# A change to a kernel

A Trainium2 kernel in raw Bass. Each change is traced through the code before it is run; then its result is given, and at the end why.

## The inputs

From the reference program:

~~~python
D_MODEL = 1024
BATCH = 1
SEQ = 512
DEPTH = 2
HEAD_DIM = 64
Q_BLOCK = 128
ROPE_THETA = 10000.0
NORM_EPS = 1e-6
A_HEADS = 4
A_V_DIM = 2 * HEAD_DIM
B_HEADS = 8
B_PATTERNS = ((128, 1), (512, 4), (2048, 16))
C_HEADS = 4
C_NOPE_DIM = 64
C_ROPE_DIM = 32
C_V_DIM = 128
C_Q_RANK = 384
C_KV_RANK = 256
D_HEADS = 4
D_HEAD_DIM = 128
MIX_WIDTH = A_HEADS * A_V_DIM + B_HEADS * HEAD_DIM
EVEN_WIDTHS = (A_HEADS * 2 * HEAD_DIM, A_HEADS * 2 * HEAD_DIM, A_HEADS * A_V_DIM,
               B_HEADS * HEAD_DIM, B_HEADS * HEAD_DIM, B_HEADS * HEAD_DIM)
ODD_WIDTHS = (C_Q_RANK, C_KV_RANK, C_ROPE_DIM,
              D_HEADS * D_HEAD_DIM, D_HEADS * D_HEAD_DIM, D_HEADS * D_HEAD_DIM)
EVEN_IN = 3072
ODD_IN = 2208
D_FF = 2816
CONV_WIDTH = 3
N_EVEN = (DEPTH + 1) // 2
N_ODD = DEPTH // 2
kernel_name = "hybrid_diff_dilated_mla_stickbreak_trunk"
_drawn_inputs = setup_inputs
def setup_inputs(seed: int = 0) -> dict:
    key = jax.random.key(seed)
    ks = iter(jax.random.split(key, 32))
    def dense(shape, fan_in):
        return jax.random.normal(next(ks), shape, jnp.float32) * (fan_in ** -0.5)
    def gain(shape):
        return 1.0 + 0.02 * jax.random.normal(next(ks), shape, jnp.float32)
    def small(shape, std):
        return std * jax.random.normal(next(ks), shape, jnp.float32)
    return {
        "x": jax.random.normal(next(ks), (BATCH, SEQ, D_MODEL), jnp.float32),
        "mix_norm_g": gain((DEPTH, D_MODEL)),
        "ffn_norm_g": gain((DEPTH, D_MODEL)),
        "final_norm_g": gain((D_MODEL,)),
        "ab_w_in": dense((N_EVEN, D_MODEL, EVEN_IN), D_MODEL),
        "a_lambda_q1": small((N_EVEN, HEAD_DIM), 0.1),
        "a_lambda_k1": small((N_EVEN, HEAD_DIM), 0.1),
        "a_lambda_q2": small((N_EVEN, HEAD_DIM), 0.1),
        "a_lambda_k2": small((N_EVEN, HEAD_DIM), 0.1),
        "a_subln_g": gain((N_EVEN, A_V_DIM)),
        "ab_w_out": dense((N_EVEN, MIX_WIDTH, D_MODEL), MIX_WIDTH),
        "cd_w_in": dense((N_ODD, D_MODEL, ODD_IN), D_MODEL),
        "c_q_norm_g": gain((N_ODD, C_Q_RANK)),
        "c_w_uq": dense((N_ODD, C_Q_RANK, C_HEADS * (C_NOPE_DIM + C_ROPE_DIM)), C_Q_RANK),
        "c_kv_norm_g": gain((N_ODD, C_KV_RANK)),
        "c_w_ukv": dense((N_ODD, C_KV_RANK, C_HEADS * (C_NOPE_DIM + C_V_DIM)), C_KV_RANK),
        "cd_w_out": dense((N_ODD, MIX_WIDTH, D_MODEL), MIX_WIDTH),
        "ffn_w_up": dense((DEPTH, D_MODEL, 2 * D_FF), D_MODEL),
        "ffn_conv_w": dense((DEPTH, CONV_WIDTH, D_FF), CONV_WIDTH),
        "ffn_conv_b": small((DEPTH, D_FF), 0.01),
        "ffn_w_down": dense((DEPTH, D_FF, D_MODEL), D_FF),
    }
def setup_inputs(seed=0):
    import zlib
    import numpy as np
    out = dict(_drawn_inputs(seed))
    spreads = {}
    factors = {'ffn_norm_g': 2.963,
     'final_norm_g': 2.995,
     'a_lambda_q1': 8.0,
     'a_subln_g': 4.072,
     'c_q_norm_g': 8.0,
     'c_kv_norm_g': 8.0,
     'ffn_conv_b': 8.0}
    for name, (base, spread) in spreads.items():
        noise = np.random.default_rng([zlib.crc32(name.encode()), seed]).standard_normal(out[name].shape)
        drawn = base * np.exp(spread * noise) if base else spread * noise
        out[name] = __import__('jax').numpy.asarray(drawn.astype(out[name].dtype))
    for name, factor in factors.items():
        out[name] = (out[name] * factor).astype(out[name].dtype)
    return out
~~~

## The kernel

This version passes the check below. Parts that the changes do not touch are left out, as marked.

~~~python
import math
from contextlib import ExitStack
import concourse.bass as bass
from concourse import mybir
SEQ, DM, DFF = 512, 1024, 2816
NT = SEQ // 128
KT = DM // 128
FT = DFF // 128
UNIT = 2048
LO_COLS = 512
IN_COLS = 4 * 384
EPS = 1e-6
# ... lines 13 to 30 left out
def trunk_program(nc, x_in, weights, consts, masks, vectors, gains, out):
    f32, f32r, bf16 = mybir.dt.float32, mybir.dt.float32r, mybir.dt.bfloat16
    ACT, ALU, AX = mybir.ActivationFunctionType, mybir.AluOpType, mybir.AxisListType
    ds = bass.ds
    n_tiles = W_ALL
    with ExitStack() as ctx:
# ... lines 37 to 41 left out
        hT_hi = sb("hT_hi", [128, KT, SEQ], f32r)
        hT_lo = sb("hT_lo", [128, KT, SEQ], f32r)
# ... lines 44 to 78 left out
        sub_gain = sb("sub_gain", [128, 128])
# ... lines 80 to 84 left out
        rstd = sb("rstd", [128, 16])
# ... lines 86 to 114 left out
        src_ready = sem("src_ready")
        turned, turn_hi, turn_lo = sem("turned"), sem("turn_hi"), sem("turn_lo")
# ... lines 117 to 135 left out
        class Own:
# ... lines 137 to 146 left out
            def loop(self, i, turns, marks):
                start, self.shift = self.n, i * marks
                def end():
                    assert self.n - start == marks, self.n - start
                    self.n, self.shift = start + turns * marks, 0
# ... lines 152 to 169 left out
        def latents_ending(n):
            return [(kind, t) for kind, t, parts in D_FILL.get(n, ()) if 1 in parts]
# ... lines 172 to 174 left out
        def c_fill(what):
            kind, t = what
            return (t, t, 0, 384) if kind == "q" else (4 + t, t, 384, 672)
# ... lines 178 to 183 left out
        def _(sp):
# ... lines 185 to 198 left out
            with sp.Fori(1, n_tiles // 2) as j:
                for slot in range(2):
                    sp.wait_ge(w_lo_ready, 2 * j + slot - 1)
                    sp.dma_start(w_raw[:, slot, :].unsqueeze(1),
                                 weights[ds(2 * j + slot, 1), :, :].rearrange("m p n -> p m n"))\
# ... lines 204 to 207 left out
            for t in range(NT):
                sp.wait_ge(front_scaled, t + 1)
                sp.wait_ge(src_ready, 5 * NT + t + 1)
# ... lines 211 to 213 left out
        def _(pool):
# ... lines 215 to 235 left out
            def rope_tile(g, t):
                pool.wait_ge(part_sum, 4 * g + (t + 1))
                src = y[:, t, ds(384 * g, 256)].rearrange("p (m d) -> p m d", m=4)
                t1, t2 = (tmp[:, j, 256 * (t % 2):256 * (t % 2) + 256].rearrange("p (m d) -> p m d", m=4) for j in range(2))
                cos, sin = (tab[:, t, :].unsqueeze(1).broadcast_to([128, 4, 64]) for tab in (cos64, sin64))
# ... lines 241 to 245 left out
                k1, k2 = (tt[:, 2:4, :].unsqueeze(2).broadcast_to([128, 2, 2, 64]) for tt in (t1, t2))
# ... lines 247 to 270 left out
            kr4 = kr.unsqueeze(2)
            t1 = c_tmp[:, 0, 0:128].rearrange("p (t d) -> p t d", t=NT).unsqueeze(2)
            t2 = c_tmp[:, 1, 0:128].rearrange("p (t d) -> p t d", t=NT).unsqueeze(2)
            c4, s4 = cos32.unsqueeze(2), sin32.unsqueeze(2)
# ... lines 275 to 280 left out
            for t in range(NT):
# ... lines 282 to 284 left out
                c4, s4 = (tab[:, t, :].unsqueeze(1).broadcast_to([128, 4, 32]) for tab in (cos32, sin32))
# ... lines 286 to 292 left out
        def _(sc):
# ... lines 294 to 333 left out
            turns = [0]
            def turn_tile(t):
                for g in range(2):
                    b = 2 * t + g
                    sc.wait_ge(turned, 8 * turns[0] + b + 1)
                    sc.activation(hT_hi[:, 4 * g:4 * g + 4, t * 128:(t + 1) * 128],
                                  ps[:, b, :].rearrange("p (j n) -> p j n", j=4), ACT.Copy).then_inc(turn_hi, 1)
            def turn():
                for t in range(NT):
                    turn_tile(t)
                turns[0] += 1
            def norm(k, n):
# ... lines 346 to 360 left out
                turn_tile(3)
                turns[0] += 1
            def half_high(count, bank, place, t):
                sc.wait_ge(half_turned, count)
                sc.activation(hT_hi[:, place:place + 4, t * 128:(t + 1) * 128],
                              ps[:, bank, :].rearrange("p (j n) -> p j n", j=4), ACT.Copy).then_inc(half_hi, 1)
            def late_half(l):
                n0, place = (W_OUT1, 0) if l else (W_OUT0, 4)
                for t in range(NT):
                    if t == 3:
                        sc.wait_ge(mm_done, 4 * (n0 + 2))
                        split_hi((n0 + 1) % 2, (n0 + 1) // 2 + 2)
                    half_high(8 * l + 5 + t, t, place, t)
            def head_highs(g):
                for m in range(2):
                    rows = slice(64 * m, 64 * m + 64)
                    sc.wait_ge(qk_turned, 3 * g + 2 * m + 1)
                    sc.activation(q_split[rows, m, :], ps[rows, 2, :], ACT.Copy, scale=0.125).then_inc(head_high, 1)
                    sc.wait_ge(qk_turned, 3 * g + 2 + m)
                    sc.activation(k_high[:, m, :], ps[:, m, :], ACT.Copy).then_inc(head_high, 1)
            def copy_low(g, u, bank):
                sc.wait_ge(mm_done, 8 * g + (u + 1))
                sc.activation(y[:, u, ds(384 * g, 384)], ps[:, bank, 0:384], ACT.Copy).then_inc(part_low, 1)
            def exp_unit(kind, g, k):
                i, m, w = unit(k)
                sc.wait_ge(max_ready, 8 * g + k + 1)
                if k >= 2:
                    sc.wait_ge(pT_ready, 8 * g + k - 1)
                if kind == "B":
                    sc.activation(probs[:, m, 0:w], ps[:, m, 0:w], ACT.Exp, bias=neg_max[:, k:k + 1])\
                      .then_inc(exp_ready, 1)
                else:
                    sc.activation(probs[:, m, 0:w], ps[:, m, 0:w], ACT.Exp, bias=neg_max[:, k:k + 1],
                                  accum_out=den[:, k:k + 1]).then_inc(exp_ready, 1)
            def copy_turned(g, k):
                i, m, w = unit(k)
                sc.wait_ge(pT_ready, 8 * g + k + 1)
                if k >= 2:
                    sc.wait_ge(pv_ready, 8 * g + k - 1)
                sc.activation(probsT[:, m, 0:w], ps[:, 2 + m, 0:w], ACT.Copy).then_inc(pT_copied, 1)
            def attention_ab(kind, g, more):
                for k in range(9):
                    if k == 0 and more:
# ... lines 404 to 409 stand in the diff
                        copy_low(g + 1, 2, 4)
# ... lines 411 to 417 stand in the diff
                        split_after(W_OUT0)
                    if k == 7 and more == "last":
                        half_high(1, 4, 0, 0)
                        half_high(2, 5, 0, 1)
                if more == "last":
                    half_high(3, 4, 0, 2)
                    half_high(4, 5, 0, 3)
                elif more:
                    copy_low(g + 2, 0, 4)
                if more:
                    head_highs(g + 1)
                    sc.wait_ge(mm_done, 8 * g + 16)
                    split_hi(1, g + 3, UNIT if more == "last" else IN_COLS)
            def attention_c(h, g):
                for s in range(2):
                    sc.wait_ge(qk_turned, 24 + 4 * (g - 8) + 2 * s + 1)
                    sc.activation(qk[0:96, s, :], ps[0:96, 4 + 2 * s, :], ACT.Copy, scale=96 ** -0.5)\
                      .then_inc(qT_ready, 1)
                for k in range(9):
                    if k < 8:
                        exp_unit("C", g, k)
                    if EARLY_FILL[g].get(k - 1) == 3:
                        split_after(W_OUT1)
                    if k >= 1:
                        copy_turned(g, k - 1)
            def mlp(l, n0):
                n1 = n0 + FT
                def pair(i, before_last_split=None):
                    for s in range(2):
                        sc.wait_ge(mm_done, 8 * i + 4 * n0 + 2 * s + 2)
                        col = V_CONV + l * FT * 4 + 4 * s
                        sc.activation(qk[:, s, :], ps[:, s, :], ACT.Identity,
                                      scale=vec[:, ds(8 * i + (col + 2), 1)],
                                      bias=vec[:, ds(8 * i + (col + 3), 1)]).then_inc(conv_started[l], 1)
                    split_after_in_loop(i, n0)
                    for s in range(2):
                        sc.wait_ge(conv_done[l], 2 * i + s + 1)
                        sc.activation(qk[:, 2 + s, :], qk[:, s, :], ACT.Silu).then_inc(silu_ready[l], 1)
                    if before_last_split:
                        before_last_split()
                    split_after_in_loop(i, n0 + 1)
                    sc.wait_ge(silu_ready[l], 2 * i + 2)
                def first_highs():
# ... lines 461 to 467 left out
                def halves(u0, kt, slot, count=4):
                    sc.activation(hT_hi[:, 4 * slot + u0:4 * slot + u0 + count, :], act[:, ds(kt, count), :], ACT.Copy)\
# ... lines 470 to 504 left out
            turns[0] += 1
# ... lines 506 to 511 left out
            copy_low(1, 0, 3)
            sc.wait_ge(lam_dots, 1)
            sc.activation(lam_s[:, 2:4], lam_s[:, 0:2], ACT.Exp).then_inc(lam_exps, 1)
            with sc.Fori(0, 4) as g:
                attention_ab("A", g, "loop")
            for g, more in ((4, "first"), (5, "next"), (6, "last"), (7, "")):
                attention_ab("B", g, more)
# ... lines 519 to 610 left out
            for t in range(NT):
# ... lines 612 to 620 left out
                sc.activation(final[:, t, 0:512], final[:, t, 0:512], ACT.Copy, scale=rstd[:, t:t + 1])\
                  .then_inc(front_scaled, 1)
        @block.vector
        def _(ve):
# ... lines 625 to 627 left out
            turns = [0]
# ... lines 629 to 635 left out
            def rsqrt(a, b):
                ve.wait_ge(sd_ready, roots[0])
                cols = slice(a, b)
                own.link(ve.reciprocal(rstd[:, cols], sd[:, cols]))
                own.link(ve.tensor_tensor(rs_a[:, cols], rstd[:, cols], rstd[:, cols], ALU.mult))
                own.link(ve.scalar_tensor_tensor(rs_a[:, cols], rs_a[:, cols], -0.5, var[:, cols], ALU.mult, ALU.mult))
                own.link(ve.scalar_tensor_tensor(rstd[:, cols], rs_a[:, cols], 1.5, rstd[:, cols], ALU.add, ALU.mult))
            def refine(a, b):
                ve.wait_ge(sd_ready, roots[0])
                cols = slice(a, b)
                own.link(ve.tensor_tensor(rs_a[:, cols], sd[:, cols], sd[:, cols], ALU.mult))
                own.link(ve.scalar_tensor_tensor(rs_a[:, cols], rs_a[:, cols], -0.5, var[:, cols], ALU.mult, ALU.mult))
                own.link(ve.scalar_tensor_tensor(rstd[:, cols], rs_a[:, cols], 1.5, sd[:, cols], ALU.add, ALU.mult))
# ... lines 649 to 652 left out
            def lows(b):
                t, g = b // 2, b % 2
                ve.wait_ge(turn_hi, 8 * turns[0] + b + 1)
                hi = hT_hi[:, 4 * g:4 * g + 4, t * 128:(t + 1) * 128]
                ve.tensor_tensor(hT_lo[:, 4 * g:4 * g + 4, t * 128:(t + 1) * 128],
                                 ps[:, b, :].rearrange("p (j n) -> p j n", j=4), hi.bitcast(f32),
                                 ALU.subtract).then_inc(turn_lo, 1)
# ... lines 660 to 666 left out
            def scale_x(k, t, dst):
                if dst is xn and t >= 2:
                    ve.wait_ge(turned, 8 * turns[0] + 2 * (t - 1))
                ve.scalar_tensor_tensor(xn[:, t % 2, :] if dst is xn else dst[:, t, :], x[:, t, :],
                                        rstd[:, t:t + 1], gain[:, :], ALU.mult, ALU.mult).then_inc(src_ready, 1)
# ... lines 672 to 674 left out
            def norm(k, n):
# ... lines 676 to 700 left out
                turns[0] += 1
# ... lines 702 to 713 left out
            def add_part(g, u):
                ve.wait_ge(mm_done, 8 * g + (u + 1))
                ve.wait_ge(part_low, 4 * (g - 1) + (u - 3))
                dst = y[:, u - 4, ds(384 * g, 384)]
                ve.tensor_tensor(dst, dst, ps[:, 4 + u % 2, 0:384], ALU.add).then_inc(part_sum, 1)
# ... lines 719 to 722 left out
                                 ps[:, bank, :].rearrange("p (j n) -> p j n", j=4), hi.bitcast(f32),
                                 ALU.subtract).then_inc(half_lo, 1)
            def add_early(n0, f, bank=None):
                c, t = f // 4, f % 4
                ve.wait_ge(mm_done, 4 * n0 + f + 1)
                xs = x[:, t, 512 * c:512 * c + 512]
                ve.tensor_tensor(xs, xs, ps[:, bank or 4 + f % 2, :], ALU.add).then_inc(early_added, 1)
            def late_half(l):
                for t in range(NT):
                    if t == 3:
                        add_early(W_OUT1 if l else W_OUT0, 7)
                    half_low(8 * l + 5 + t, t, 0 if l else 4, t)
            def max_unit(g, k):
                i, m, w = unit(k)
                ve.wait_ge(scores_ready, 8 * g + k + 1)
                ve.tensor_reduce(neg_max[:, k:k + 1], ps[:, m, 0:w], AX.X, ALU.max, negate=True).then_inc(max_ready, 1)
            def weigh_unit(g, k):
                i, m, w = unit(k)
                ve.wait_ge(exp_ready, 8 * g + k + 1)
                ve.scalar_tensor_tensor(probs[:, m, 0:w], probs[:, m, 0:w], 1.0, cmul[:, 512 - w:512],
                                        ALU.mult, ALU.mult, accum_out=den[:, k:k + 1]).then_inc(mult_ready, 1)
            def heads_out(kind, h, g, i):
                bank = ps[:, 6 + i % 2, :]
                ve.wait_ge(pv_ready, 8 * g + 2 * i + 2)
                own.link(ve.reciprocal(rden[:, 2 * i:2 * i + 2], den[:, 2 * i:2 * i + 2]))
                if kind == "A":
                    own.link(ve.tensor_scalar(o_tmp[:, :], bank[:, 128:256], rden[:, 2 * i + 1:2 * i + 2], neg_lam[:, :],
                                              ALU.mult, ALU.mult))
                    o = y[:, i, ds(384 * h, 128)]
                    own.link(ve.scalar_tensor_tensor(o, bank[:, 0:128], rden[:, 2 * i:2 * i + 1],
                                                     o_tmp[:, :], ALU.mult, ALU.add))
                    ve.scalar_tensor_tensor(o_tmp[:, :], o, 1.0, o, ALU.mult, ALU.mult,
                                            accum_out=ss[:, ds(h + 4 * i, 1)]).then_inc(o_ready, 1)
                    ve.wait_ge(o_ready, 4 * g + (i + 1))
                elif kind == "B":
                    ve.tensor_tensor(y[:, i, ds(384 * g, 128)].rearrange("p (m d) -> p m d", m=2),
                                     bank[:, 0:128].rearrange("p (m d) -> p m d", m=2),
                                     rden[:, 2 * i:2 * i + 2].unsqueeze(2).broadcast_to([128, 2, 64]),
                                     ALU.mult).then_inc(o_ready, 1)
                else:
                    ve.tensor_tensor(o_C[:, i, h * 256:(h + 1) * 256].rearrange("p (m d) -> p m d", m=2),
                                     bank[:, 0:256].rearrange("p (m d) -> p m d", m=2),
                                     rden[:, 2 * i:2 * i + 2].unsqueeze(2).broadcast_to([128, 2, 128]),
# ... lines 766 to 780 stand in the diff
                        weigh_unit(g, k)
                    if k == 1:
                        split_lo(2 * g + 3, 1, IN_COLS if more else UNIT)
                    if k == 5 and more:
                        split_lo(2 * g + 4, 0, UNIT if more == "last" else IN_COLS)
                    if k in between:
                        between[k]()
                if more == "last":
                    half_low(3, 4, 0, 2)
# ... lines 790 to 795 stand in the diff
                    ve.wait_ge(qk_turned, 24 + 4 * (g - 8) + 2 * s + 2)
                    ve.tensor_copy(qk[0:96, 2 + s, :], ps[0:96, 5 + 2 * s, :]).then_inc(kT_ready, 1)
                    if s == 0:
                        add_early(W_OUT1, 4 * (g - 8), 2)
                for k in range(11):
                    if k < 8:
                        max_unit(g, k)
                    if k >= 4 and k % 2 == 0:
                        heads_out("C", h, g, (k - 4) // 2)
                    f = EARLY_FILL[g].get(k)
                    if f is not None:
                        add_early(W_OUT1, f)
            def late_first(n, t):
                ve.wait_ge(mm_done, 4 * n + (1, 2, 3, 6)[t])
                part = x[:, t, 0:512]
                ve.tensor_tensor(part, part, ps[:, t, :], ALU.add)
            def mlp(l, n0):
                ve.sem_inc(val_bank_free[l], 2)
                n1 = n0 + FT
                def pair(i, before_values=None):
                    for s in range(2):
                        col = V_CONV + l * FT * 4 + 4 * s
                        ve.wait_ge(conv_started[l], 2 * i + s + 1)
                        own.link(ve.scalar_tensor_tensor(qk[:, s, 1:SEQ], ps[:, s, 0:SEQ - 1],
                                                         vec[:, ds(8 * i + (col + 1), 1)], qk[:, s, 1:SEQ],
                                                         ALU.mult, ALU.add))
                        ve.scalar_tensor_tensor(qk[:, s, 2:SEQ], ps[:, s, 0:SEQ - 2], vec[:, ds(8 * i + col, 1)],
                                                qk[:, s, 2:SEQ], ALU.mult, ALU.add).then_inc(conv_done[l], 1)
                    if before_values:
                        before_values()
                    for s in range(2):
                        ve.wait_ge(silu_ready[l], 2 * i + s + 1)
                        ve.wait_ge(mm_done, 8 * i + 4 * (n0 + 1) + 2 * s + 2)
                        ve.tensor_tensor(act[:, ds(2 * i + s, 1), :], ps[:, 2 + s:3 + s, :], qk[:, 2 + s:3 + s, :],
                                         ALU.mult).then_inc(val_bank_free[l], 1)
                def first_lows():
                    for u in (0, 2):
                        ve.wait_ge(act_hi[l], u + 2)
                        ve.tensor_tensor(first_lo[:, u:u + 2, :], act[:, u:u + 2, :], first_hi[:, u:u + 2, :].bitcast(f32),
                                         ALU.subtract).then_inc(act_lo[l], 2)
                with ve.Fori(0, FT // 2 - 1) as i:
                    end = own.loop(i, FT // 2 - 1, 2)
                    pair(i)
                    end()
                pair(FT // 2 - 1, first_lows)
                def lows_of(done, u0, kt, slot, count=4):
                    ve.wait_ge(act_hi[l], done)
                    places = slice(4 * slot + u0, 4 * slot + u0 + count)
                    ve.tensor_tensor(hT_lo[:, places, :], act[:, ds(kt, count), :], hT_hi[:, places, :].bitcast(f32),
# ... lines 845 to 870 left out
            scale_x(0, 1, xn)
            tile_lows(1)
            tile_variance(0, 2)
            rsqrt(2, 3)
            scale_x(0, 2, xn)
            tile_variance(0, 3)
            rsqrt(3, 4)
            scale_x(0, 3, xn)
            copy_whole(0)
            tile_lows(2)
            tile_lows(3)
            turns[0] += 1
            copy_whole(1)
            ve.wait_ge(ident_loaded, 16)
            own.mark(ve.tensor_copy(ident_bf[:, :], ident))
            ve.wait_ge(cst_loaded, 16)
            ve.wait_ge(mask_loaded, 16)
            ve.tensor_copy(mask_bf[:, :], masks_f32).then_inc(masks_ready, 1)
            ve.wait_ge(vec_loaded, 16)
            for j in range(2):
                a = V_LAM + 128 * j
                own.link(ve.tensor_tensor(o_tmp[:, 64 * j:64 * j + 64], vec[:, a:a + 64], vec[:, a + 64:a + 128], ALU.mult))
            ve.tensor_reduce(lam_s[:, 0:2], o_tmp[:, :].rearrange("p (a n) -> p a n", a=2), AX.X, ALU.add)\
              .then_inc(lam_dots, 1)
            own.mark(ve.tensor_scalar(sub_gain[:, :], vec[:, V_SUB:V_SUB + 128], 1.0 - LAM_INIT, None, ALU.mult))
            def rope(t):
                copy_whole(t)
                ve.wait_ge(turned, 8)
                ve.wait_ge(part_sum, t + 1)
                src = y[:, t, 0:256].rearrange("p (m d) -> p m d", m=4)
                t1, t2 = (xn[:, t - 2, 256 * j:256 * j + 256].rearrange("p (m d) -> p m d", m=4) for j in range(2))
                cos, sin = (tab[:, t, :].unsqueeze(1).broadcast_to([128, 4, 64]) for tab in (cos64, sin64))
                own.mark(ve.tensor_tensor(t1, src, cos, ALU.mult))
                own.mark(ve.tensor_tensor(t2[:, :, 0:32], src[:, :, 32:64], sin[:, :, 0:32], ALU.mult))
                own.link(ve.tensor_tensor(t2[:, :, 32:64], src[:, :, 0:32], sin[:, :, 32:64], ALU.mult))
                ve.tensor_tensor(stage_q(t), t1[:, 0:2, :], t2[:, 0:2, :], ALU.add).then_inc(rope_ready, 1)
                k1, k2 = (tt[:, 2:4, :].unsqueeze(2).broadcast_to([128, 2, 2, 64]) for tt in (t1, t2))
                ve.tensor_tensor(stage_k(t), k1, k2, ALU.add).then_inc(rope_ready, 1)
            rope(2)
            rope(3)
            split_lo(2, 0, IN_COLS)
            head_lows(0)
            ve.wait_ge(lam_exps, 1)
# ... lines 914 to 932 stand in the diff
            norm(1, W_OUT0 + 2)
            mlp(0, W_UP0)
            norm(2, W_DQK - 2)
            def d_key(h):
                ve.wait_ge(mm_done, 4 * ((W_DQK, W_DQK + 1, W_D23, W_D23 + 1)[h]) + 4)
                ve.tensor_copy(dk[:, h, :], ps[:, (1, 3, 5, 5)[h], :]).then_inc(d_k, 1)
            for h in range(2):
                d_key(h)
            for t in range(NT):
                ve.wait_ge(mm_done, 4 * (W_DV + 1) + t + 1)
                ve.tensor_copy(dv[:, t, :], ps[:, 4 + t, :]).then_inc(dv_copied, 1)
            def copy_latent(what):
                j, t, a, b = c_fill(what)
                ve.wait_ge(latent_sum, j + 1)
                ve.tensor_copy(c_tok[:, t, a:b], ps[:, 4 + j % 2, 0:b - a]).then_inc(c_copied, 1)
            def copy_turned(n):
                p, i, m, w = d_unit(n)
                ve.wait_ge(d_turned, n + 1)
                if n >= 2:
                    ve.wait_ge(d_pv, n - 1)
                ve.tensor_copy(probsT[:, m, 0:w], ps[:, 2 + m, 0:w]).then_inc(d_copied, 1)
            def copy_out(n):
                p, i, m, w = d_unit(n)
                ve.wait_ge(d_pv, n + 2)
                ve.tensor_copy(o_D[:, i, 256 * p:256 * p + 256], ps[:, 6 + n // 2 % 2, 0:256]).then_inc(d_out, 1)
            def turned_low(c):
                ve.wait_ge(c_hi, c + 1)
                ve.scalar_tensor_tensor(hT_lo[:, c, :], ps[:, C_BANK[c], :], vec[:, V_CG + c:V_CG + c + 1],
                                        hT_hi[:, c, :].bitcast(f32), ALU.mult, ALU.subtract).then_inc(c_lo, 1)
            for n in range(16):
                p, i, m, w = d_unit(n)
                ve.wait_ge(d_soft, n + 1)
                sp_ = d_sums[:, m, 0:w]
                ve.scalar_tensor_tensor(sp_, ps[:, m, 0:w], 0.0, tmp[:, m, 0:w], ALU.max, ALU.add).then_inc(d_sp, 1)
                ve.wait_ge(d_sp, n + 1)
                own.link(ve.tensor_tensor_scan(sp_[:, ::-1], sp_[:, ::-1], sp_[:, ::-1], 0.0, ALU.add, ALU.max))
                ve.tensor_tensor(sp_, ps[:, m, 0:w], sp_, ALU.subtract).then_inc(d_arg, 1)
                if n in (4, 7):
                    d_key(2 + n // 7)
                for what in latents_ending(n):
                    copy_latent(what)
                if n >= 2:
                    copy_turned(n - 2)
# ... lines 976 to 980 left out
                if n == 14:
                    refine(0, 4)
# ... lines 983 to 993 left out
            for t in range(NT):
                ve.wait_ge(mm_done, 4 * (W_C + 2) + 2 * t + 2)
                ve.tensor_scalar(q_tok[:, t, :], ps[:, UQ_BANK[t], 0:384], rstd[:, t:t + 1], None, ALU.mult)\
                  .then_inc(q_scaled, 1)
                if t == 0:
                    refine(4, 8)
            for t in range(NT):
                ve.wait_ge(mm_done, 4 * W_UKV + t + 1)
                kv = ps[:, UKV_BANK[t]:UKV_BANK[t] + 2, 0:384].rearrange("p c (h d) -> p c h d", h=2)
                ve.tensor_scalar(k_tok[:, t, :].rearrange("p (c h d) -> p c h d", c=2, h=2)[:, :, :, 0:64],
                                 kv[:, :, :, 0:64], rstd[:, 4 + t:5 + t], None, ALU.mult)
                ve.tensor_scalar(v_tok[:, t, :].rearrange("p (c h d) -> p c h d", c=2, h=2),
                                 kv[:, :, :, 64:192], rstd[:, 4 + t:5 + t], None, ALU.mult).then_inc(kv_scaled, 1)
# ... lines 1007 to 1019 left out
            def scale_back(t):
                ve.scalar_tensor_tensor(final[:, t, 512:1024], x[:, t, 512:1024], rstd[:, t:t + 1], gain[:, 512:1024],
                                        ALU.mult, ALU.mult).then_inc(src_ready, 1)
            for t in range(NT):
# ... lines 1024 to 1032 left out
                own.link(ve.reciprocal(rstd[:, at], sd[:, at]))
                own.link(ve.tensor_tensor(rs_a[:, at], rstd[:, at], rstd[:, at], ALU.mult))
                own.link(ve.scalar_tensor_tensor(rs_a[:, at], rs_a[:, at], -0.5, var[:, at], ALU.mult, ALU.mult))
                ve.scalar_tensor_tensor(rstd[:, at], rs_a[:, at], 1.5, rstd[:, at], ALU.add, ALU.mult)\
# ... lines 1037 to 1040 left out
        def _(pe):
            PASSES = ((hT_hi, w_hi), (hT_hi, w_lo), (hT_lo, w_hi))
            BY_UNIT = [(k, m) for k in range(4) for m in range(3)]
            LOW_LAST = [(k, m) for m in (0, 2, 1) for k in range(4)]
            turns = [0]
            def turn_tile(t, source, ready):
                for j in range(KT):
                    if j % 4 == 0:
                        ready(t, j // 4)
                    ins = pe.transpose(ps[:, 2 * t + j // 4, 128 * (j % 4):128 * (j % 4) + 128], source(t, j), ident)
                    if j % 4 == 3:
                        ins.then_inc(turned, 1)
            def turn(source, ready):
                for t in range(NT):
                    turn_tile(t, source, ready)
                turns[0] += 1
            norms = [0]
            def turn_xn(t):
                turn_tile(t, lambda t, j: xn[:, t % 2, j * 128:(j + 1) * 128],
                          lambda t, g: pe.wait_ge(src_ready, src_base() + t + 1) if g == 0 else None)
            def src_base():
                return 4 * norms[0] + (4 if norms[0] else 0)
            def last_two(n, a_part, b_part, b_ready=None, a_bank=4, a_ready=None):
                for step in ("A0", "A1", "A2", "B0", "B1", "A3", "x0", "B2", "x1", "B3"):
                    t = int(step[1])
                    if step[0] == "x":
                        if not final_norm():
                            turn_xn(t)
                        continue
                    k0, first = a_part if step[0] == "A" else b_part
                    if a_ready and step[0] == "A":
                        a_ready(t)
                    slot = (n + (step[0] == "B")) % 2
                    if step == "A0":
                        pe.wait_ge(w_lo_ready, n + 1)
                    if step == "B0":
                        pe.wait_ge(w_hi_ready, n + 2)
                        if b_ready:
                            b_ready()
                    products = LOW_LAST if step == "B0" else BY_UNIT
                    for k, m in products:
                        if step == "B0" and (k, m) == (0, 1):
                            pe.wait_ge(w_lo_ready, n + 2)
                        h, w = PASSES[m]
                        bank = t + (4 if step[0] == "B" else a_bank)
                        ins = pe.matmul(ps[:, bank, :], h[:, k0 + k, t * 128:(t + 1) * 128],
                                        w[:, slot, k * 512:(k + 1) * 512], start=first and (k, m) == products[0],
                                        stop=(step[0] == "B" or a_bank == 0) and (k, m) == products[-1])
                    ins.then_inc(mm_done, 1)
            def final_norm():
                return norms[0] == 4
            def first_tile(tile):
# ... lines 1093 to 1106 stand in the diff
                                        h[:, k, 256 * half:256 * half + 256],
                                        start=(k, m) == products[0], stop=(k, m) == products[-1])
                    if half:
# ... lines 1110 to 1116 stand in the diff
                for t in range(NT):
                    if before:
                        before(t)
                    for k in range(nk):
                        for n, (h, w) in enumerate(PASSES):
                            ins = pe.matmul(ps[:, banks[t], 0:width], h[:, k0 + k, t * 128:(t + 1) * 128],
                                            w[:, slot, k * width:(k + 1) * width],
                                            start=first and k == 0 and n == 0,
                                            stop=last and k == nk - 1 and n == 2)
                    ins.then_inc(mm_done, inc)
            def channels(slot, s, bank, pitch=256):
                for k in range(KT):
                    for n, (h, w) in enumerate(PASSES):
                        ins = pe.matmul(bank, w[:, slot, k * pitch + 128 * s:k * pitch + 128 * s + 128], h[:, k:k + 1, :],
                                        start=k == 0 and n == 0, stop=k == KT - 1 and n == 2)
                ins.then_inc(mm_done, 2)
            def tok_ready(t):
                pe.wait_ge(turn_lo, 8 * (turns[0] - 1) + 2 * t + 2)
            def half_source(l, early):
                if l == 0:
                    j0 = 0 if early else 4
                    return lambda t, j: y[:, t, 384 * (j0 + j):384 * (j0 + j) + 128]
                o = o_D if early else o_C
                return lambda t, j: o[:, t, j * 128:(j + 1) * 128]
            def turn_half(source, t, bank):
                for j in range(4):
                    ins = pe.transpose(ps[:, bank, 128 * j:128 * j + 128], source(t, j), ident)
                ins.then_inc(half_turned, 1)
            def early_turn(l, t):
                if l == 0:
                    pe.wait_ge(src_ready, 4 + t + 1)
                    if t < 2:
                        pe.wait_ge(part_sum, 4 * 7 + t + 3)
                    else:
                        pe.wait_ge(half_lo, t - 1)
                    turn_half(half_source(0, True), t, 4 + t % 2)
                else:
                    pe.wait_ge(kv_scaled, (1, 1, 3, 3)[t])
                    turn_half(half_source(1, True), t, O_BANK[t])
            def early_product(l, n0, place, f, bank=None):
                c, t = f // 4, f % 4
                if t == 0:
                    pe.wait_ge(w_lo_ready, n0 + c + 1)
# ... lines 1160 to 1189 left out
            def part_product(g, u, bank, passes, first, last):
                half, t = u // 4, u % 4
                for k in range(4):
                    for n in passes:
                        h_, w_ = PASSES[n]
                        ins = pe.matmul(ps[:, bank, 0:384], h_[:, 4 * half + k, t * 128:(t + 1) * 128],
                                        w_[:, half, k * 384:(k + 1) * 384], start=first and k == 0 and n == passes[0],
# ... lines 1197 to 1209 left out
            def turn_probs(kind, g, k):
                i, m, w = unit(k)
                if kind == "B":
# ... lines 1213 to 1220 left out
            def values(kind, g, k):
# ... lines 1222 to 1225 left out
                for b in range(i + 1):
                    if kind == "A":
                        v, o = y[:, b, ds(384 * g + 256, 128)], ps[:, 6 + i % 2, 128 * m:128 * m + 128]
                    elif kind == "B":
                        v, o = y[:, b, ds(384 * g + (256 + 64 * m), 64)], ps[:, 6 + i % 2, 64 * m:64 * m + 64]
# ... lines 1231 to 1235 left out
            def attention_ab(kind, g, more):
                for k in range(10):
                    if k < 8:
# ... lines 1239 to 1246 left out
                        if kind == "B":
# ... lines 1248 to 1252 left out
                    if k == 9 and more:
                        turn_qk(g + 1)
                    if more and k in NEXT_PART:
                        part(g + 1, NEXT_PART[k])
                    if more == "last" and k == 7:
                        early_turn(0, 0)
                        early_turn(0, 1)
                    elif more and k == 7:
                        part(g + 2, PART_AFTER[k])
                    if not more and k in OUT_FILL:
                        early_product(0, W_OUT0, 0, OUT_FILL[k])
                    if 1 <= k <= 8:
                        turn_probs(kind, g, k - 1)
                    if k >= 2:
                        values(kind, g, k - 2)
                    if more == "last" and k == 8:
                        early_turn(0, 2)
                        early_turn(0, 3)
                if more == "last":
                    early_product(0, W_OUT0, 0, 0)
                elif more:
# ... lines 1274 to 1312 left out
            def mlp(l, n0):
                def pair(i, first=False):
                    for half in range(2):
                        if first and half == 0:
                            first_tile(n0)
                            continue
                        pe.wait_ge(w_lo_ready, 2 * i + (n0 + half + 1))
                        for s in range(2):
                            if half:
                                pe.wait_ge(val_bank_free[l], 2 * i + s + 1)
                            channels(half, s, ps[:, 2 * half + s:2 * half + s + 1, :])
                    pe.wait_ge(conv_done[l], 2 * i + 2)
                pair(0, first=True)
# ... lines 1326 to 1328 left out
                def down_tile(slot, parts, last, wait_w, wait_lo, beside=False):
                    pe.wait_ge(w_lo_ready, wait_w)
                    pe.wait_ge(act_lo[l], wait_lo)
                    for c, units, first, stop, incs in parts:
                        for t in range(NT):
                            if beside and t == 2:
                                pe.wait_ge(val_bank_free[l], 2 + FT)
                            for u in units:
                                for n, (h, w) in enumerate(PASSES):
# ... lines 1338 to 1341 left out
                                    ins = pe.matmul(ps[:, 4 * c + t, :], a[:, t * 128:(t + 1) * 128],
                                                    w[:, slot, u * 512:(u + 1) * 512],
                                                    start=first and u == units[0] and n == 0,
# ... lines 1345 to 1360 left out
            def group_0(t, half, passes=(0, 2, 1), units=range(4), inc=0):
                for n in passes:
                    if n == 0:
                        pe.wait_ge(turn_hi, 2 * t + half + 1)
                    if n == 2 or t:
                        pe.wait_ge(turn_lo, 2 * t + half + 1)
                    h_, w_ = PASSES[n]
                    for k in units:
                        ins = pe.matmul(ps[:, FIRST_BANK[t], 0:384], h_[:, 4 * half + k, t * 128:(t + 1) * 128],
                                        w_[:, half, k * 384:(k + 1) * 384], start=half == 0 and n == 0 and k == 0,
                                        stop=half == 1 and n == 1 and k == 3)
                if inc:
                    ins.then_inc(mm_done, inc)
            turn_xn(0)
# ... lines 1375 to 1382 left out
            turn_xn(1)
# ... lines 1384 to 1389 left out
            turn_xn(2)
            pe.wait_ge(part_sum, 1)
            turn_xn(3)
# ... lines 1393 to 1396 left out
            turns[0] += 1
# ... lines 1398 to 1406 left out
            with pe.Fori(0, 4) as g:
                attention_ab("A", g, "loop")
            for g, more in ((4, "first"), (5, "next"), (6, "last"), (7, "")):
                attention_ab("B", g, more)
# ... lines 1411 to 1416 left out
            for half in range(2):
                pe.wait_ge(w_lo_ready, W_DV + half + 1)
                tokens_tile((W_DV + half) % 2, half == 0, half == 1, 4 * half, 4, 512, range(4, 8))
            def d_project(a, b):
                for step in range(a, b):
# ... lines 1422 to 1428 left out
                    for n, (h, w) in enumerate(PASSES):
                        ins = pe.matmul(ps[:, 4 + block % 2:5 + block % 2, :], w[:, tile % 2, col:col + 128], h[:, k:k + 1, :],
                                        start=k == 0 and n == 0, stop=k == KT - 1 and n == 2)
                    if k == KT - 1:
                        ins.then_inc(mm_done, 2)
            def latent(what, parts):
# ... lines 1435 to 1437 left out
                for part in parts:
# ... lines 1439 to 1444 left out
                    for k in ((range(cut), range(cut, KT))[part]):
                        col = width * (k - cut * part) + (3 * 384 if j >= 4 and part == 0 else 0)
                        for m, (h, w) in enumerate(PASSES):
                            ins = pe.matmul(ps[:, 4 + j % 2, 0:width], h[:, k, t * 128:(t + 1) * 128],
                                            w[:, (n + part) % 2, col:col + width],
                                            start=k == 0 and m == 0, stop=k == KT - 1 and m == 2)
# ... lines 1451 to 1507 left out
            for n in range(16):
# ... lines 1509 to 1520 left out
                for kind, t, parts in D_FILL.get(n, ()):
                    latent((kind, t), parts)
# ... lines 1523 to 1573 left out
def _weight_tiles(ab_w_in, ab_w_out, cd_w_in, c_w_uq, c_w_ukv, cd_w_out, ffn_w_up, ffn_w_down):
# ... lines 1575 to 1585 left out
    def tokens(w):
        w = w.reshape(KT, 128, -1)
# ... lines 1588 to 1591 left out
    def channels(w, width=256):
        w = w.reshape(KT, 128, -1)
# ... lines 1594 to 1600 left out
    qkv = ab_w_in[0].reshape(KT, 128, 2, 3, 4, 128).transpose(2, 4, 0, 1, 3, 5).reshape(8, 2, 4, 128, 384)
# ... lines 1602 to 1606 left out
    latent_q, latent_kv = (cd[:, a:b].reshape(KT, 128, b - a) for a, b in ((0, 384), (384, 672)))
# ... lines 1608 to 1613 left out
def kernel(x, mix_norm_g, ffn_norm_g, final_norm_g, ab_w_in, a_lambda_q1, a_lambda_k1, a_lambda_q2, a_lambda_k2,
# ... lines 1615 to 1636 left out
    args = [nc.dram_tensor(name, v.shape, mybir.dt.from_np(v.dtype), kind="ExternalInput").ap()
            for name, v in arrays.items()]
    out = nc.dram_tensor("out", (1, SEQ, DM), mybir.dt.float32, kind="ExternalOutput").ap()
# ... lines 1640 to 1642 left out
~~~

## The check

Each version is built for the chip and then run in the instruction-level simulator with its race detector on. The run must end, and the outputs must be finite and agree with the reference within bounds. A version can fail by a data race, a semaphore race, a deadlock, NaN or inf, wrong values, a read of memory that it has not written, or a refusal by the build. The simulator fills memory that was never written with NaN and refuses most reads of bytes that still belong to an earlier tile.

## Change 1, to the kernel above

~~~diff
--- before.py
+++ after.py
@@ -404,6 +404,8 @@
                         copy_low(g + 1, 1, 5)
                     if k < 8:
                         exp_unit(kind, g, k)
+                    if k == 3 and more:
+                        copy_low(g + 1, 3, 5)
                     if k >= 1:
                         copy_turned(g, k - 1)
                     if k == 1 and more:
@@ -411,7 +413,6 @@
                     if k == 1 and kind == "B" and more == "first":
                         inverse_root(0, 16)
                     if k == 3 and more:
-                        copy_low(g + 1, 3, 5)
                         sc.wait_ge(mm_done, 8 * g + 12)
                         split_hi(0, g + 3, UNIT if more == "last" else IN_COLS)
                     if k == 4 and not more:
@@ -766,15 +767,19 @@
                                      ALU.mult).then_inc(o_ready, 1)
             def attention_ab(kind, g, more, between={}):
                 for k in range(9):
-                    if k < 8:
+                    if (k == 4 or k == 7 and kind == "A") and more:
+                        add_part(g + 1, k)
+                    if 1 <= k < 8:
                         max_unit(g, k)
                     if k == 8 and more == "last":
                         half_low(1, 4, 0, 0)
                         half_low(2, 5, 0, 1)
                     if k >= 4 and k % 2 == 0:
                         heads_out(kind, g, g, (k - 4) // 2)
-                    if 4 <= k <= 7 and more:
+                    if k in (5, 6) and more:
                         add_part(g + 1, k)
+                    if k == 6 and kind == "B" and more:
+                        add_part(g + 1, 7)
                     if not more and k in OUT_ADD:
                         add_early(W_OUT0, OUT_ADD[k])
                     if kind == "B" and k < 8:
@@ -790,6 +795,7 @@
                     half_low(4, 5, 0, 3)
                 if more:
                     head_lows(g + 1)
+                    max_unit(g + 1, 0)
                 heads_out(kind, g, g, 3)
             def attention_c(h, g):
                 for s in range(2):
@@ -914,19 +920,20 @@
             own.link(ve.tensor_tensor(neg_lam[:, :], lam_s[:, 3:4], lam_s[:, 2:3], ALU.subtract))
             own.link(ve.tensor_scalar(neg_lam[:, :], neg_lam[:, :], -LAM_INIT, None, ALU.add))
             ve.wait_ge(masks_ready, 1)
+            max_unit(0, 0)
             with ve.Fori(0, 4) as g:
                 end = own.loop(g, 4, 12)
                 attention_ab("A", g, "loop")
                 end()
             variance(0, 16, 1.0 / 128)
-            def sub_norm(t):
-                for h in range(4):
-                    o = y[:, ds(t, 1), 384 * h:384 * h + 128]
-                    ins = ve.scalar_tensor_tensor(o, o, rstd[:, ds(4 * t + h, 1)], sub_gain[:, :].unsqueeze(1),
-                                                  ALU.mult, ALU.mult)
-                ins.then_inc(src_ready, 1)
-            between = {4: {3: lambda: refine(0, 16), 6: lambda: sub_norm(0)}, 5: {3: lambda: sub_norm(1), 7: lambda: sub_norm(2)},
-                       6: {3: lambda: sub_norm(3)}}
+            def sub_norm(t, h):
+                o = y[:, t, 384 * h:384 * h + 128]
+                ins = ve.scalar_tensor_tensor(o, o, rstd[:, 4 * t + h:4 * t + h + 1], sub_gain[:, :], ALU.mult, ALU.mult)
+                if h == 3:
+                    ins.then_inc(src_ready, 1)
+            def sub_norms(first):
+                return {k: lambda n=first + k: sub_norm(n // 4, n % 4) for k in range(9) if first + k < 16}
+            between = {4: {3: lambda: refine(0, 16)}, 5: sub_norms(0), 6: sub_norms(9)}
             for g, more in ((4, "first"), (5, "next"), (6, "last"), (7, "")):
                 attention_ab("B", g, more, between.get(g, {}))
             late_half(0)
@@ -1093,14 +1100,21 @@
                 slot = tile % 2
                 pe.wait_ge(w_hi_ready, tile + 1)
                 for half, s in ((0, 0), (0, 1), (1, 0), (1, 1)):
-                    pe.wait_ge(turn_lo, 8 * turns[0] + 4 * half + 4)
-                    if half == 0 and s == 0:
-                        products = [(k, m) for m in (0, 2, 1) for k in range(KT)]
+                    if half == 0:
+                        pe.wait_ge(turn_lo, 8 * turns[0] + 4)
+                    else:
+                        pe.wait_ge(turn_hi, 8 * turns[0] + 8)
+                    if s == 0:
+                        products = [(k, m) for m in ((0, 1, 2) if half else (0, 2, 1)) for k in range(KT)]
                     else:
                         products = [(k, m) for k in range(KT) for m in range(3)]
                     for k, m in products:
                         if half == 0 and s == 0 and (k, m) == (0, 1):
                             pe.wait_ge(w_lo_ready, tile + 1)
+                        if half and s == 0 and (k, m) == (0, 2):
+                            pe.wait_ge(turn_lo, 8 * turns[0] + 8)
+                        if half == 0 and s == 1 and (k, m) == (4, 0):
+                            turn_xn(3)
                         h, w = PASSES[m]
                         ins = pe.matmul(ps[:, s, 256 * half:256 * half + 256],
                                         w[:, slot, k * 256 + 128 * s:k * 256 + 128 * s + 128],
@@ -1110,7 +1124,6 @@
                         ins.then_inc(mm_done, 2)
                     elif s == 0:
                         turn_xn(2)
-                        turn_xn(3)
                 turns[0] += 1
                 norms[0] += 1
             def tokens_tile(slot, first, last, k0, nk, width, banks, before=None, offset=0, inc=1):
~~~

### Trace

**Step 1. Hunks in order.**
- ScalarE `attention_ab`: `copy_low(g + 1, 3, 5)` moves from after `copy_turned(g, 2)` to before it (bank 5, `y`, `part_low`).
- VectorE `attention_ab`: `max_unit(g, 0)` leaves the body. `add_part` 4 moves before `max_unit(4)`. `add_part` 7 goes before `max_unit(7)` for A and into k=6 for B.
- VectorE tail: `max_unit(g + 1, 0)` now precedes `heads_out(..., 3)`.
- VectorE setup: `max_unit(0, 0)` before the loop; `sub_norm(t, h)` split into 16 pieces over groups 5 and 6.
- TensorE `first_tile`: half 1 starts on `turn_hi`, with a later `turn_lo` wait; `turn_xn(3)` moves inside half 0, s=1.

**Step 2. Can the ScalarE move deadlock?** `copy_low(g+1,3,5)` waits `mm_done` 8g+12, i.e. part 3. It now stands before `copy_turned(g,2)`, on which `values(g,2)` at TensorE k=4 presumably depends. Part 3 must therefore issue no later than TensorE k=4. `NEXT_PART` is left out, but the old order bounds it. For B, VectorE ran `add_part(4)` before `weigh_unit(4)`, and `turn_probs(4)` runs at TensorE k=5 after that trip's part. So part 4 sits at k≤5. The dictionary gives one part per k, and the monotone `mm_done` thresholds need ascending parts, so part 3 sits at k≤4, ahead of that trip's `values`. The order of `part_low` stays 0,1,2,3. The later `sc.wait_ge(mm_done, 8 * g + 12)` still guards `split_hi`.

**Step 3. `add_part(4)` before `max_unit(4)`.** It waits `mm_done` 8(g+1)+5 and `part_low` 4g+1; the first low copy is long past. Part 4 at TensorE k≤5 must not need `max_unit(4)`. Scores 4 and 5 reuse the banks of units 2 and 3, whose maxima are done. `turn_probs(4)` and scores 6 come after part 4. The weights of half 1 come from `split_lo(2 * g + 3, 1, ...)` at VectorE k=1. No cycle.

**Step 4. `add_part(7)`.** For B it now precedes `weigh_unit(6)`, needed by `turn_probs(6)` at TensorE k=7. Part 7 must issue before that. With g=6, `early_turn(0, 1)` at TensorE k=7 waits `part_sum` 4·7+1+3=32, the count of `add_part(7,7)`, and it stands before `turn_probs`. So part 7 issues at k≤7 ahead of `turn_probs(6)`, and the same dictionary serves g=4 and 5. Bank 5 is freed by add 5 at VectorE k=5. For A, add 7 stands before `max_unit(7)`, which on TensorE `turn_probs(7)` at k=8 is the first to need, again after the part. Each of 4, 5, 6, 7 is added once: A at k=4,5,6,7; B at 4,5,6 and 7 in trip 6. In trip 6 the line `if k in (5, 6)` precedes the B line, so `part_sum` order holds.

**Step 5. Count of maxima.** Unit 0 of g=0 comes from the new line before `Fori`. Trip g=0 ends with unit 0 of g=1, trip g=3 with g=4, group 6 with g=7; group 7 has `more` empty and adds none. Units 1 to 7 stay in the body. `max_ready` therefore climbs as 8g+k+1 demands; group 8 in `attention_c` still does its own k=0. `own.loop(g, 4, 12)` needs twelve marks: `heads_out` A links three times, four calls, and `max_unit` has none. The assertion holds.

**Step 6. Overwrite hazards of the early maximum.** `neg_max[:, 0:1]` was read by exp (g,0). `scores_ready` 8(g+1)+1 follows `turn_qk(g+1)` on TensorE and the head copies, far behind that exp. The maximum lets exp (g+1,0) run before `heads_out(g,3)`: does it hit `den`? It writes `den[:, 0:1]`, while `heads_out(g,3)` reads `den[:, 6:8]`; columns 0:2 were consumed by `heads_out(g,0)` through a linked reciprocal. `probs[:, 0]` was last read by `turn_probs(g,6)`, and ScalarE passed `pT_ready` 8g+8 in `copy_turned(g,7)`. In PSUM, `heads_out(g,3)` reads bank 7; unit 0 uses bank 0 and its values go to bank 6. Bank 7 is rewritten at unit 2, whose maximum comes after `heads_out(g,3)`. Bank 6 was read by `heads_out(g,2)` at k=8; the wait in `values` that covers it is left out.

**Step 7. Does scores (g+1,0) wait on `heads_out(g,3)`?** If it did, VectorE would hang. `heads_out(g,3)` needs `pv_ready` 8g+8, from TensorE k=9, before the next scores. The score waits in lines 1239–1252 are left out. Nothing printed makes scores use bank 7, `den` or `y[:, 3]` of head g. For g=6, `early_product(0, W_OUT0, 0, 0)` comes between; its `half_low(3)` and `half_low(4)` precede `head_lows` on VectorE. For g=0, `head_lows(0)` and `masks_ready` precede the new wait. The loops are per engine, so a wait at one body's end on another engine's next trip is met.

**Step 8. `sub_norm`.** Group 5 covers n=0..8, group 6 n=9..15 at k=0..6. `src_ready` rises at h=3: n=3, 7, 11, 15, four times as before. VectorE is strict FIFO per the Trainium skill's PSUM page, so the earlier heads of a tile precede the marked one. `rstd` comes from `refine(0, 16)` in group 4, k=3, linked. TensorE asks for `src_ready` 5 and 6 at k=7 of group 6, and 7 and 8 at k=8; n=15 is at VectorE k=6, ahead of `half_low(1)` at k=8 and behind, among others, `add_part` 6 and 7, closed in step 4. Operands are `[128,128]`, `[128,1]`, `[128,128]` in SBUF: legal. The lambda binds `n` by default, so no late binding.

**Step 9. `first_tile` sources.** Half 0 reads token columns 0:256, tiles 0 and 1, after `turn_lo` +4. Half 1 reads tiles 2 and 3 after `turn_hi` +8. For s=0 it orders m as 0, 1, 2: two passes of `hT_hi`, then at `(0, 2)` the `turn_lo` +8 wait, before any `hT_lo` read. The s=1 group comes after it. `w_lo` was awaited at half 0, s=0. All 24 products still run, with start on `products[0]`.

**Step 10. `turn_xn(3)` inside an open group.** At half 0, s=1, `(4, 0)` occurs once. The transposes write banks 6 and 7; the open group is in bank 1. The skill's PSUM page limits clearing to the bank written, so bank 1's bits survive. `scale_x(k, 3)` waits `turned` +4, tile 1, already issued, so `src_ready` arrives. The old user of banks 6 and 7 was added to `x` before tile 3 was scaled. `turn_hi` +8 needs tile 3 turned, which precedes half 1. `ident` and `norms[0]` are unchanged at that point. Banks 0 and 1 were released by `turn_lo` +4.

**Step 11. Weighing.** No count breaks, and no printed path shows a cycle or an unordered access. The riskiest new access is exp (g+1,0) writing `den[:, 0:1]` while `heads_out(g,3)` is pending; `den[:, 2 * i:2 * i + 2]` with i=3 closes it. What remains is a deadlock through unseen score or part waits. The forecast is a pass.

Verdict before the run: it passes the check (chance of passing: 84 in 100).

### Result

The version passed the check.

## Why change 1 passed

A near version deadlocked:

~~~text
DeadlockException: Deadlock detected!
simulate(): machine quiescent with 21 timeline(s) still parked — deadlock:
  core 0 I-2070: parked on SemWait { wait: SyncWait { sync_type: semaphore, id: 132, ant_name: Some("head_high"), wait_mode: sem_ge_imm, wait_value: Some(21), wait_reg: None }, receive_overhead_ns: 7 }
  core 0 I-3921: parked on SemWait { wait: SyncWait { sync_type: semaphore, id: 131, ant_name: Some("part_sum"), wait_mode: sem_ge_imm, wait_value: Some(24), wait_reg: None }, receive_overhead_ns: 12 }
[cut]
~~~

From that version to this one:

~~~diff
--- before.py
+++ after.py
@@ -779,4 +779,6 @@
                     if k in (5, 6) and more:
                         add_part(g + 1, k)
+                    if k == 6 and kind == "B" and more:
+                        add_part(g + 1, 7)
                     if not more and k in OUT_ADD:
                         add_early(W_OUT0, OUT_ADD[k])
~~~

For B groups, the narrowed test `if k in (5, 6) and more:` no longer covers unit 7, and the early test admits k=7 only with `kind == "A"`. The place that could most easily break is thus the fourth add. `if k == 6 and kind == "B" and more:` with `add_part(g + 1, 7)` supplies it, so each B trip with `more` raises `part_sum` four times. It follows add 6, so the order holds. It stands before `weigh_unit(6)`, and `turn_probs` needs that only after part 7 has been issued.

The near version lacks just these two lines. Groups 0 to 4 bring `part_sum` to 20; trip g=4 then adds units 4, 5 and 6, giving 23. `turn_qk(5)` on TensorE, called at k=9 of group 4, waits for 4·5+4 = 24, the value in the message, so I-3921 is likely that wait. I-2070 waits for `head_high` 21 = 4·5+1, the first increment of `head_highs(5)`, likely held up because the turning of group 5's q and k stands behind that wait. The rule comes from the code and the message: a `wait_ge` is met only if the remaining increments reach its value.

The trace in hindsight. The forecast was right. Step 4 decided it: it counts "B at 4,5,6 and 7 in trip 6", exactly the add whose loss stalls the near version, and orders it before `weigh_unit(6)`. Recounted: `part_sum` 32 for `early_turn(0, 1)`, twelve marks, 24 products, `turned` +4.

No step's conclusion proves false here. Step 6 is too wide in one clause: exp writes `den[:, 0:1]` only outside kind B, because the B branch of `exp_unit` has no `accum_out`; for B `weigh_unit` writes it, after `heads_out(g,3)` in VectorE's order.

Steps 2, 3 and 4 bounded `NEXT_PART` without seeing it. Step 7 rested on unseen score waits, step 6 on an unseen wait for bank 6, and step 10 on unseen adds into `x`. Step 8 leans on strict FIFO for four writes under one increment. The pass settles the deadlock doubts for the simulator; the chip was not run.

To carry over. When a loop's condition is split by kind or trip to move an incrementing call, recount the calls per trip for each kind and compare the total with the highest wait on that semaphore.
